# A change to a kernel

A Trainium2 kernel in Tile for eight cores. Each change is traced through the code before it is run; then its result is given, and at the end why.

## The reference

~~~python
import math
import jax, jax.numpy as jnp
from jax import lax
import numpy as np
D_MODEL = 1024
BATCH = 1
SEQ = 1024
DEPTH = 2
N_MIXERS = 2
HEAD_DIM = 64
N_HEADS = D_MODEL // HEAD_DIM
Q_BLOCK = 128
CONV_WIDTH = 31
CONV_INNER = D_MODEL
FFN_DIM = 2816
FFN_CONV_WIDTH = 3
EPS = 1e-6
N_A = (DEPTH + 1) // 2
N_B = DEPTH // 2
kernel_name = "fox_conformer_convffn_hybrid"
def rms_norm(x, g):
    xf = x.astype(jnp.float32)
    y = xf * lax.rsqrt(jnp.mean(xf * xf, axis=-1, keepdims=True) + EPS)
    return (y * g.astype(jnp.float32)).astype(x.dtype)
def causal_dwconv(x, w):
    k, c = w.shape
    return lax.conv_general_dilated(
        x, w[:, None, :].astype(x.dtype), window_strides=(1,), padding=[(k - 1, 0)],
        dimension_numbers=("NWC", "WIO", "NWC"), feature_group_count=c)
def fox_attention(h, w_in, b_f, q_g, k_g, w_o):
    b, s, d = h.shape
    proj = h @ w_in
    q = proj[..., :d].reshape(b, s, N_HEADS, HEAD_DIM)
    k = proj[..., d:2 * d].reshape(b, s, N_HEADS, HEAD_DIM)
    v = proj[..., 2 * d:3 * d].reshape(b, s, N_HEADS, HEAD_DIM)
    f_logit = (proj[..., 3 * d:] + b_f).astype(jnp.float32)
    log_f = jax.nn.log_sigmoid(f_logit)
    cum = jnp.transpose(jnp.cumsum(log_f, axis=1), (0, 2, 1))
    q = rms_norm(q, q_g).astype(jnp.float32)
    k = rms_norm(k, k_g).astype(jnp.float32)
    q = jnp.transpose(q, (0, 2, 1, 3))
    k = jnp.transpose(k, (0, 2, 1, 3))
    v = jnp.transpose(v, (0, 2, 1, 3)).astype(jnp.float32)
    scale = 1.0 / math.sqrt(HEAD_DIM)
    outs = []
    for i in range(s // Q_BLOCK):
        q0, q1 = i * Q_BLOCK, (i + 1) * Q_BLOCK
        qb = q[:, :, q0:q1]
        kb, vb = k[:, :, :q1], v[:, :, :q1]
        logits = jnp.einsum("bhqd,bhkd->bhqk", qb, kb) * scale
        logits = logits + (cum[:, :, q0:q1, None] - cum[:, :, None, :q1])
        qpos = jnp.arange(q0, q1)[:, None]
        kpos = jnp.arange(q1)[None, :]
        logits = jnp.where(kpos <= qpos, logits, -jnp.inf)
        p = jax.nn.softmax(logits, axis=-1)
        outs.append(jnp.einsum("bhqk,bhkd->bhqd", p, vb))
    o = jnp.concatenate(outs, axis=2)
    o = jnp.transpose(o, (0, 2, 1, 3)).reshape(b, s, d).astype(h.dtype)
    return o @ w_o
def conformer_conv(h, w_pw1, b_pw1, w_dw, b_dw, ln_g, w_pw2, b_pw2):
    u = h @ w_pw1 + b_pw1
    a, g = jnp.split(u, 2, axis=-1)
    u = a * jax.nn.sigmoid(g)
    u = causal_dwconv(u, w_dw) + b_dw
    u = rms_norm(u, ln_g)
    u = jax.nn.silu(u)
    return u @ w_pw2 + b_pw2
def conv_ffn(h, w_up, w_dw, b_dw, w_down):
    u = h @ w_up
    u = causal_dwconv(u, w_dw) + b_dw
    gate, val = jnp.split(u, 2, axis=-1)
    return (jax.nn.silu(gate) * val) @ w_down
def setup_float32(seed: int = 0) -> dict:
    key = jax.random.key(0)
    ks = iter(jax.random.split(key, 32))
    D, H, C, F = D_MODEL, N_HEADS, CONV_INNER, FFN_DIM
    out_scale = (2 * DEPTH) ** -0.5
    def nrm(shape, scale):
        return jax.random.normal(next(ks), shape, jnp.float32) * scale
    def gain(shape):
        return 1.0 + nrm(shape, 0.02)
    x = jax.random.normal(next(ks), (BATCH, SEQ, D), jnp.float32)
    fg_base = jnp.linspace(0.0, 4.0, H, dtype=jnp.float32)
    return {
        "x": x,
        "fox_norm_g": gain((N_A, D)),
        "fox_w_in": nrm((N_A, D, 3 * D + H), D ** -0.5),
        "fox_b_f": fg_base[None, :] + nrm((N_A, H), 0.1),
        "fox_q_g": gain((N_A, H, HEAD_DIM)),
        "fox_k_g": gain((N_A, H, HEAD_DIM)),
        "fox_w_o": nrm((N_A, D, D), D ** -0.5 * out_scale),
        "conv_norm_g": gain((N_B, D)),
        "conv_w_pw1": nrm((N_B, D, 2 * C), D ** -0.5),
        "conv_b_pw1": nrm((N_B, 2 * C), 0.02),
        "conv_w_dw": nrm((N_B, CONV_WIDTH, C), CONV_WIDTH ** -0.5),
        "conv_b_dw": nrm((N_B, C), 0.02),
        "conv_ln_g": gain((N_B, C)),
        "conv_w_pw2": nrm((N_B, C, D), C ** -0.5 * out_scale),
        "conv_b_pw2": nrm((N_B, D), 0.02),
        "ffn_norm_g": gain((DEPTH, D)),
        "ffn_w_up": nrm((DEPTH, D, 2 * F), D ** -0.5),
        "ffn_w_dw": nrm((DEPTH, FFN_CONV_WIDTH, 2 * F), FFN_CONV_WIDTH ** -0.5),
        "ffn_b_dw": nrm((DEPTH, 2 * F), 0.02),
        "ffn_w_down": nrm((DEPTH, F, D), F ** -0.5 * out_scale),
    }
def reference_float32(x, fox_norm_g, fox_w_in, fox_b_f, fox_q_g, fox_k_g, fox_w_o,
              conv_norm_g, conv_w_pw1, conv_b_pw1, conv_w_dw, conv_b_dw, conv_ln_g,
              conv_w_pw2, conv_b_pw2,
              ffn_norm_g, ffn_w_up, ffn_w_dw, ffn_b_dw, ffn_w_down):
    for i in range(DEPTH):
        j = i // N_MIXERS
        if i % N_MIXERS == 0:
            h = rms_norm(x, fox_norm_g[j])
            x = x + fox_attention(h, fox_w_in[j], fox_b_f[j], fox_q_g[j], fox_k_g[j], fox_w_o[j])
        else:
            h = rms_norm(x, conv_norm_g[j])
            x = x + conformer_conv(h, conv_w_pw1[j], conv_b_pw1[j], conv_w_dw[j], conv_b_dw[j],
                                   conv_ln_g[j], conv_w_pw2[j], conv_b_pw2[j])
        h = rms_norm(x, ffn_norm_g[i])
        x = x + conv_ffn(h, ffn_w_up[i], ffn_w_dw[i], ffn_b_dw[i], ffn_w_down[i])
    return x
_drawn_inputs = setup_float32
def setup_float32(seed=0):
    import zlib
    import numpy as np
    out = dict(_drawn_inputs(seed))
    spreads = {}
    factors = {'fox_norm_g': 7.938,
     'fox_q_g': 8.0,
     'fox_k_g': 8.0,
     'conv_norm_g': 42.18,
     'conv_b_pw1': 40.837,
     'conv_b_dw': 38.148,
     'conv_ln_g': 62.578,
     'conv_b_pw2': 22.042,
     'ffn_norm_g': 4.776,
     'ffn_b_dw': 5.086}
    for name, (base, spread) in spreads.items():
        noise = np.random.default_rng([zlib.crc32(name.encode()), seed]).standard_normal(out[name].shape)
        drawn = base * np.exp(spread * noise) if base else spread * noise
        out[name] = __import__('jax').numpy.asarray(drawn.astype(out[name].dtype))
    for name, factor in factors.items():
        out[name] = (out[name] * factor).astype(out[name].dtype)
    return out
def setup_inputs():
    return {k: jnp.asarray(v).astype(jnp.bfloat16) for k, v in setup_float32(0).items()}
def reference(**inputs):
    out = reference_float32(**{k: v.astype(jnp.float32) for k, v in inputs.items()})
    return jax.tree.map(lambda v: v.astype(jnp.bfloat16), out)
~~~

## The kernel

This version passes the check below. Parts that the changes do not touch are left out, as marked.

~~~python
from concourse import mybir
import concourse.bass as bass
from concourse.masks import make_identity, make_upper_triangular, make_causal_mask
D = mybir.dt
BF = D.bfloat16
F = D.float32
FR = D.float32r
A = mybir.ActivationFunctionType
O = mybir.AluOpType
X = mybir.AxisListType.X
EPS = 1e-6
ALL = [list(range(8))]
AX = ("core_a", "core_b", "hbm")
CW = (128, 128, 96)
# ... lines 15 to 22 left out
def kernel(tc, ins, outs):
    nc = tc.nc
    pe, dve, act, pool, sp = nc.tensor, nc.vector, nc.scalar, nc.gpsimd, nc.sync
    x = ins["x"][0]
    out = outs[0]
    pid = nc.partition_id()
# ... lines 29 to 32 left out
    with tc.sbuf_pool(name="per", bufs=1) as per, tc.sbuf_pool(name="wts", bufs=1) as wts:
        idb = per.tile([128, 128], BF, name="idb")
        make_identity(nc, idb[:])
        idf = per.tile([128, 128], F, name="idf")
        make_identity(nc, idf[:])
        idr = per.tile([128, 128], FR, name="idr")
        dve.tensor_copy(idr[:], idf[:])
        onesf = per.tile([128, 128], F, name="onesf")
        dve.memset(onesf[:], 1.0)
        onesr = per.tile([128, 128], FR, name="onesr")
        dve.tensor_copy(onesr[:], onesf[:])
        onesb = per.tile([128, 1], BF, name="onesb")
        dve.memset(onesb[:], 1.0)
        mhalf = per.tile([128, 8], F, name="mhalf")
        dve.memset(mhalf[:], -0.5)
        mask = per.tile([128, 128], BF, name="mask")
        make_causal_mask(nc, mask[:], -1e30)
        trif = per.tile([128, 128], F, name="trif")
        make_upper_triangular(nc, trif[:], 1.0)
        trir = per.tile([128, 128], FR, name="trir")
        dve.tensor_copy(trir[:], trif[:])
        xres = per.tile([128, 8, 128], F, name="xres")
        V1T = per.tile([128, 40], F, name="V1T")
        V2T = per.tile([128, 3], F, name="V2T")
        wq = per.tile([128, 32], F, name="wq")
        epsc = per.tile([128, 1], F, name="epsc")
        dve.memset(epsc[:], EPS)
        F2T = per.tile([128, 4, 3, 4], F, name="F2T")
        hb2 = per.tile([128, 1], F, name="hb2")
        oT = per.tile([128, 8, 128], BF, name="oT")
        with tc.sbuf_pool(name="p1", bufs=1, reuse_waits="tile") as p1, \
                tc.psum_pool(name="ps1", bufs=1, reuse_waits="tile") as ps:
            xb = [p1.tile([128, 1024], BF, name=f"xb{j}") for j in range(8)]
            gr = p1.tile([8, 128], BF, name="gr")
# ... lines 67 to 73 stand in the diff
                    ksl = slice(4 * kh, 4 * kh + 4)
                    for s in range(3):
# ... lines 76 to 89 stand in the diff
                sp.dma_start(out=wo[:, r:r + 2, :], in_=wov[:, r:r + 2, :])
            def load_up(l, gate=None):
                t = wts.tile([128, 2, 8, 352], BF, name=f"up{l}", tag="up")
                if gate is not None:
                    dve.tensor_copy(t[0:1, :, 0:8:4, 0], gate[0:1, 0:2, 0:2])
                wu = ins["ffn_w_up"][l].rearrange("(k p) n -> p k n", p=128)
                for g in range(2):
                    for k in range(0, 8, 4):
                        sp.dma_start(out=t[:, g, k:k + 4, :],
                                     in_=wu[:, k:k + 4, bass.ds(pid * 352 + g * 2816, 352)])
                return t
            def load_wd(l, gate=None):
                ts = []
                wv_ = ins["ffn_w_down"][l].rearrange("(r c) d -> c r d", r=8)
                for c in range(3):
                    t = wts.tile([128, 8, 1024], BF, name=f"wd{l}{c}", tag=f"wd{c}")
                    if gate is not None:
                        dve.tensor_copy(t[0:1, 0:8:2, 0], gate[0:1, 0:4, 0])
                    for r in range(0, 8, 2):
                        sp.dma_start(out=t[0:CW[c], r:r + 2, :], in_=wv_[c * 128:c * 128 + CW[c], r:r + 2, :])
# ... lines 110 to 116 stand in the diff
                sp.dma_start(out=V1[s * 8:s * 8 + 8, :], in_=ins[nm][l].rearrange("(k p) -> k p", p=128))
            Wr = p1.tile([32, 128], BF, name="Wr")
            dve.memset(Wr[:], 0.0)
            dw = ins["conv_w_dw"][0]
            for q in range(4):
                sp.dma_start(out=Wr[q * 8 + 1:q * 8 + 8, :].rearrange("a (s c) -> a s c", s=4),
                             in_=dw[3:31, 32 * q:32 * q + 32].rearrange("(a s) c -> a s c", s=4))
                sp.dma_start(out=Wr[q * 8:q * 8 + 1, 32:128].rearrange("a (s c) -> a s c", s=3),
                             in_=dw[0:3, 32 * q:32 * q + 32].rearrange("(a s) c -> a s c", a=1))
            V2 = p1.tile([3, 128], BF, name="V2")
            sp.dma_start(out=V2[0:1, :], in_=ins["conv_b_dw"][:, :])
            for g in range(2):
                sp.dma_start(out=V2[1 + g:2 + g, :], in_=ins["conv_b_pw1"][0:1, bass.ds(pid * 128 + g * 1024, 128)])
            F2 = p1.tile([4, 4, 352], BF, name="F2")
            for l in range(2):
                sp.dma_start(out=F2[0:3, 2 * l:2 * l + 2, :],
                             in_=ins["ffn_w_dw"][l].rearrange("k (g n) -> k g n", g=2)[:, :, bass.ds(pid * 352, 352)])
                for g in range(2):
                    sp.dma_start(out=F2[3:4, 2 * l + g, :],
                                 in_=ins["ffn_b_dw"][l:l + 1, bass.ds(pid * 352 + g * 2816, 352)])
            wd0 = load_wd(0)
            pw1 = wts.tile([128, 2, 8, 128], BF, name="pw1")
            pwv = ins["conv_w_pw1"][0].rearrange("(k p) n -> p k n", p=128)
            for g in range(2):
                sp.dma_start(out=pw1[:, g, :, :], in_=pwv[:, :, bass.ds(pid * 128 + g * 1024, 128)])
            tp = ps.tile([128, 8, 128], BF, name="tp", tag="sm", bufs=4)
            pe.transpose(tp[:, 0, 0:8], gr[:], idb[0:8, 0:8])
# ... lines 144 to 154 stand in the diff
            pg = ps.tile([128, 512], F, name="pg", tag="sm", bufs=4)
            pe.matmul(pg[:, 0:130], lhsT=onesf[0:1, :], rhs=rowf[:, 0:130], start=True, stop=True)
            gg = p1.tile([128, 130], F, name="gg")
            dve.tensor_copy(gg[:], pg[:, 0:130])
            QT = p1.tile([66, 2, 1024], FR, name="QT")
            KT = p1.tile([66, 2, 1024], FR, name="KT")
# ... lines 161 to 226 stand in the diff
                prev = list(range(4 * g + 3))
                for jp in prev:
                    a0 = max(0, jp + 1 - 4 * g)
# ... lines 230 to 246 stand in the diff
                n = (i + 1) * 128
# ... lines 248 to 260 stand in the diff
            def aP(i, h):
                P, m = st.pop((i, h))
                t = ps.tile([128, 8, 128], BF, name="pt", tag="sm", bufs=4)
# ... lines 264 to 270 stand in the diff
                t = ps.tile([128, 512], F, name="pv", tag="sm", bufs=4)
                for k in range(i + 1):
                    pe.matmul(t[:, 0:64], lhsT=PT[:, k, :], rhs=vS[:, k, h * 64:h * 64 + 64],
                              start=(k == 0), stop=(k == i))
# ... lines 275 to 338 stand in the diff
        with tc.sbuf_pool(name="p2", bufs=1, reuse_waits="tile") as p2, \
                tc.psum_pool(name="ps2", bufs=1, reuse_waits="tile") as ps:
            def bank(nm):
                return ps.tile([128, 512], F, name=nm, tag="b", bufs=8)
            pw2 = wts.tile([128, 8, 1024], BF, name="pw2", tag="wo")
            pw2v = ins["conv_w_pw2"][0].rearrange("(r p) d -> p r d", p=128)
            def a2a(src, dst):
                with tc.collective(replica_groups=ALL, shared_outs=[dst], sems=1) as cc:
                    inc = cc.remote_dma_broadcast_einops(dst, src, remote_sem=cc.sems[0],
                                                         rearrange="R p S f -> S p R f")
                    cc.wait_inc(cc.sems[0], inc, acquire=[dst])
            def rstd_bcast(sqs):
                if isinstance(sqs, list):
                    pss = bank("pss")
                    for n, s in enumerate(sqs):
                        pe.matmul(pss[:, 0:1], lhsT=s, rhs=onesb[:], start=(n == 0), stop=(n == 7))
                    sqs = pss[:, 0:1]
                v = p2.tile([128, 2], F, name="rv", bufs=2)
                dve.tensor_scalar(v[:, 0:1], sqs, 1.0 / 1024, EPS, O.mult, O.add)
                pool.tensor_tensor(v[:, 1:2], v[:, 0:1], mhalf[:, 0:1], O.pow)
                dg = p2.tile([128, 128], FR, name="rdg", bufs=2)
                dve.tensor_scalar(dg[:], idf[:], v[:, 1:2], None, O.mult)
                pr = bank("pr")
                pe.matmul(pr[:, 0:128], lhsT=onesr[:], rhs=dg[:], start=True, stop=True)
                return pr
            def resid_ag(produce, res, gcol):
# ... lines 365 to 368 left out
                with tc.collective(replica_groups=ALL, shared_outs=[h[:] for h in hx] + [Rg[:]], sems=5) as cc:
                    for c in range(4):
                        b = produce(c)
                        n_ = xn[:, 2 * c:2 * c + 2, :]
                        dve.tensor_tensor(n_, b[:, 0:256].rearrange("p (m t) -> p m t", m=2),
                                          res[:, 2 * c:2 * c + 2, :], O.add)
                        xg = p2.tile([128, 2, 128], BF, name="xg", bufs=3)
                        for m in range(2):
                            act.activation(xg[:, m, :], xn[:, 2 * c + m, :], A.Copy,
                                           scale=V1T[:, gcol + 2 * c + m:gcol + 2 * c + m + 1])
                        inc = cc.remote_dma_broadcast_einops(hx[c][:].rearrange("p r m t -> p r (m t)"),
                                                             xg[:].rearrange("p m t -> p (m t)"),
                                                             remote_sem=cc.sems[c], repeat="R p f -> S p R f")
                        sq = p2.tile([128, 2, 128], BF, name="sqx", bufs=4)
                        act.activation(sq[:], n_, A.Square)
                        sqs += [sq[:, 0, :], sq[:, 1, :]]
# ... lines 385 to 387 left out
                    cc.remote_dma_broadcast_einops(Rg[:], rs[:], remote_sem=cc.sems[4], repeat="R p f -> S p R f")
                    for c in range(4):
                        cc.wait_inc(cc.sems[c], inc, acquire=[hx[c][:]])
                    cc.wait_inc(cc.sems[4], inc, acquire=[Rg[:]])
                return xn, hx, Rg
            def proj_T(w, a):
                def produce(c):
                    b = bank("po")
                    for m in range(2):
                        mm = 2 * c + m
                        for r in range(8):
                            pe.matmul(b[:, m * 128:(m + 1) * 128], lhsT=w[:, r, mm * 128:(mm + 1) * 128],
                                      rhs=a[:, r, :], start=(r == 0 and m == 0), stop=(r == 7),
                                      skip_group_check=True)
                    return b
                return produce
            def proj_H(w, a):
                bs = [bank("po") for _ in range(4)]
                def mm(m, r, start):
                    pe.matmul(bs[m // 2][:, (m % 2) * 128:(m % 2 + 1) * 128], lhsT=w[:, r, m * 128:(m + 1) * 128],
                              rhs=a[:, r, :], start=start, stop=(r == 7), skip_group_check=True)
                for r in range(4):
                    for m in range(8):
                        mm(m, r, r == 0 and m % 2 == 0)
                def produce(c):
                    for m in (2 * c, 2 * c + 1):
                        for r in range(4, 8):
                            mm(m, r, False)
                    return bs[c]
                return produce
            def ffn_up(l, up, hx, Rg):
                aA = [p2.tile([128, 8, 128], BF, name=f"aA{c}", bufs=1) for c in range(3)]
                with tc.collective(replica_groups=ALL, shared_outs=[a[:] for a in aA], sems=3) as cc:
                    for c in range(3):
# ... lines 422 to 429 stand in the diff
                                    for kc, t, g, m in order:
                                        k = 2 * kc + m
                                        pe.matmul(bk[t][g][0:w_, :], lhsT=up[:, g, k, c * 128:c * 128 + w_],
                                                  rhs=hx[kc][:, 4 * t:4 * t + 4, m, :], start=(k == 0), stop=(k == 7))
                        ac = p2.tile([128, 8, 128], BF, name="ac", bufs=2)
                        if c == 2:
                            dve.memset(ac[96:128], 0.0)
                        us = [p2.tile([128, 1026], F, name=f"u{g}", bufs=2) for g in range(2)]
                        for g in range(2):
                            dve.memset(us[g][0:w_, 0:2], 0.0)
                        for t in range(2):
                            cv = []
                            for g in range(2):
                                u = us[g]
                                o = 2 + t * 512
                                fw = F2T[0:w_, 2 * l + g, c, :]
                                dve.tensor_tensor(u[0:w_, o:o + 512].rearrange("p (r t) -> p r t", r=4),
                                                  bk[t][g][0:w_, :].rearrange("p (r t) -> p r t", r=4),
# ... lines 448 to 454 stand in the diff
                                else:
                                    dve.scalar_tensor_tensor(s[0:w_], u[0:w_, o - 1:o + 511], fw[:, 1:2], s[0:w_], O.mult, O.add)
                                dve.scalar_tensor_tensor(s[0:w_], u[0:w_, o - 2:o + 510], fw[:, 0:1], s[0:w_], O.mult, O.add)
                                cv.append(s)
                            sg = p2.tile([128, 512], F, name="sg", bufs=2)
                            act.activation(sg[0:w_], cv[0][0:w_], A.Silu)
                            (dve if c == 2 else pool).tensor_tensor(
                                ac[0:w_, 4 * t:4 * t + 4, :].rearrange("p r t -> p (r t)"),
                                sg[0:w_], cv[1][0:w_], O.mult)
                        inc = cc.remote_dma_broadcast_einops(aA[c][:], ac[:], remote_sem=cc.sems[c],
                                                             rearrange="R p S f -> S p R f")
                        if c == 1:
                            cc.wait_inc(cc.sems[0], inc, acquire=[aA[0][:]])
                            cc.wait_inc(cc.sems[1], inc, acquire=[aA[1][:]])
                    cc.wait_inc(cc.sems[2], inc, acquire=[aA[2][:]])
                return aA
            def down_T(wd, aA):
                bs = [bank("pd") for _ in range(4)]
                for c in range(2):
                    for r in range(8):
                        for m in range(8):
                            pe.matmul(bs[m // 2][:, (m % 2) * 128:(m % 2 + 1) * 128],
                                      lhsT=wd[c][:, r, m * 128:(m + 1) * 128], rhs=aA[c][:, r, :],
                                      start=(c == 0 and r == 0 and m % 2 == 0), stop=False, skip_group_check=True)
                def produce(c4):
                    for mi in range(2):
                        m = 2 * c4 + mi
                        for r in range(8):
                            pe.matmul(bs[c4][:, mi * 128:(mi + 1) * 128],
                                      lhsT=wd[2][0:96, r, m * 128:(m + 1) * 128], rhs=aA[2][0:96, r, :],
                                      start=False, stop=(r == 7), skip_group_check=True)
# ... lines 486 to 488 left out
            a2a(oT[:], oA[:])
            x1, hx, Rg = resid_ag(proj_T(wo, oA), xres, 0)
            dve.tensor_copy(pw2[0:1, 0:8:2, 0], Rg[0:1, 0:4, 0])
            for r in range(0, 8, 2):
                sp.dma_start(out=pw2[:, r:r + 2, :], in_=pw2v[:, r:r + 2, :])
# ... lines 494 to 497 left out
            dve.tensor_tensor(ist[:], idf[:, 0:32], idf[:, 32:64], O.add)
            dve.tensor_tensor(ist[:], ist[:], idf[:, 64:96], O.add)
            dve.tensor_tensor(ist[:], ist[:], idf[:, 96:128], O.add)
            wst = p2.tile([128, 32, 32], BF, name="wst")
            dve.tensor_tensor(wst[:], ist[:].unsqueeze(1).to_broadcast([128, 32, 32]),
                              wq[:].unsqueeze(2).to_broadcast([128, 32, 32]), O.mult)
# ... lines 504 to 506 left out
            for m in range(8):
                pool.tensor_scalar(xb2[:, m, :], x2[:, m, :], V1T[:, 32 + m:33 + m], None, O.add)
            cO = p2.tile([128, 8, 128], BF, name="cO")
            v4 = "p (r t) -> p r t"
            for t in range(2):
                bk = [bank("pw") for _ in range(2)]
# ... lines 513 to 522 left out
                dve.tensor_tensor(g_[:].rearrange(v4, r=4), bk[1][:].rearrange(v4, r=4), rv, O.mult)
                act.activation(g_[:], g_[:], A.Tanh, bias=hb2[:], scale=0.5)
                act.activation(g_[:], g_[:], A.Copy, bias=0.5, scale=0.5)
                dve.tensor_tensor(a_[:].rearrange(v4, r=4), bk[0][:].rearrange(v4, r=4), rv, O.mult)
                dve.scalar_tensor_tensor(cu[:], a_[:], V2T[:, 1:2], g_[:], O.add, O.mult)
                n = 0
                for q in range(4):
                    for s in range(4):
                        o = 31 - s + t * 512
                        e = (dve.tensor_copy, act.copy, dve.tensor_copy, dve.tensor_copy,
# ... lines 533 to 535 left out
            for t in range(2):
                b = bank("pc")
                for a in range(8):
                    for q in range(4):
                        pe.matmul(b[32 * q:32 * q + 32, :], lhsT=wst[:, q * 8 + a, :],
                                  rhs=cU[:, q, t * 512 + 4 * a:t * 512 + 4 * a + 512],
                                  start=(a == 0), stop=(a == 7), skip_group_check=True, tile_position=(0, 32 * q))
                act.activation(cO[:, 4 * t:4 * t + 4, :].rearrange("p r t -> p (r t)"), b[:], A.Identity,
                               bias=V2T[:, 0:1])
# ... lines 545 to 551 left out
            dve.scalar_tensor_tensor(gd[:], pG[:, 0:128], 1.0, idf[:], O.mult, O.mult, accum_out=gs[:])
# ... lines 553 to 556 left out
            for r2 in range(4):
                zf = p2.tile([128, 2, 128], F, name="zf", bufs=3)
                for r in range(2):
                    rr_ = 2 * r2 + r
                    dve.scalar_tensor_tensor(zf[:, r, :], cA[:, rr_, :], V1T[:, 24 + rr_:25 + rr_], rs[:], O.mult, O.mult)
                act.activation(z[:, 2 * r2:2 * r2 + 2, :], zf[:], A.Silu)
# ... lines 563 to 565 left out
            x3r = p2.tile([128, 8, 128], FR, name="x3r")
            act.copy(x3r[:], x3[:])
            bs = [bank("pf") for _ in range(2)]
            for m in range(8):
                pe.matmul(bs[m // 4][:, (m % 4) * 128:(m % 4 + 1) * 128], lhsT=x3r[:, m, :], rhs=idr[:],
                          start=(m % 4 == 0), stop=False, skip_group_check=True)
            for c in range(2):
                for r in range(8):
                    for s in range(2):
                        pe.matmul(bs[s][:], lhsT=aA[c][:, r, :], rhs=wd1[c][:, r, s * 512:(s + 1) * 512],
                                  start=False, stop=False, skip_group_check=True)
            fin = [p2.tile([128, 8, 2, 128], BF, name=f"hx{c}", bufs=1) for c in range(4)]
            fin = [f[:].rearrange("p r m t -> p r (m t)") for f in fin]
            with tc.collective(replica_groups=ALL, shared_outs=fin, sems=4) as cc:
                for s in range(4):
                    b = bs[s // 2][:, (s % 2) * 256:(s % 2) * 256 + 256]
                    for r in range(8):
                        pe.matmul(b, lhsT=aA[2][0:96, r, :], rhs=wd1[2][0:96, r, s * 256:(s + 1) * 256],
                                  start=False, stop=(r == 7), skip_group_check=True)
                    fo = p2.tile([128, 256], BF, name="fo", bufs=4)
                    (act.copy if s % 2 else dve.tensor_copy)(fo[:], b)
                    inc = cc.remote_dma_broadcast_einops(fin[s], fo[:], remote_sem=cc.sems[s],
                                                         repeat="R p f -> S p R f")
                for s in range(4):
                    cc.wait_inc(cc.sems[s], inc, acquire=[fin[s]])
            ov = out[0].rearrange("(r p) d -> p r d", p=128)
            for s in range(4):
                (sp if s % 2 else act).dma_start(out=ov[:, :, s * 256:(s + 1) * 256], in_=fin[s])
~~~

## The check

Each version is built for the chip and then run in the instruction-level simulator with its race detector on. The run must end, and the outputs must be finite and agree with the reference within bounds. A version can fail by a data race, a semaphore race, a deadlock, NaN or inf, wrong values, a read of memory that it has not written, or a refusal by the build. The simulator fills memory that was never written with NaN and refuses most reads of bytes that still belong to an earlier tile. Tile gives a tile its slot at its first write; tiles of one tag take their slots in the order in which the code first writes them, while other ready work may be reordered; a deadlock over slots is found when the kernel is built.

## Change 1, to the kernel above

~~~diff
--- before.py
+++ after.py
@@ -67,7 +67,9 @@
             win = p1.tile([128, 8, 386], BF, name="win")
             row = p1.tile([1, 264], BF, name="row")
             wv = ins["fox_w_in"][0].rearrange("(k p) n -> p k n", p=128)
+            xown = p1.tile([128, 1024], BF, name="xown")
             with tc.manual_schedule(engines={mybir.EngineType.SP}):
+                sp.dma_start(out=xown[:], in_=x[bass.ds(pid * 128, 128), :])
                 sp.dma_start(out=gr[:], in_=ins["fox_norm_g"][0].rearrange("(k p) -> k p", p=128))
                 sp.dma_start(out=xb[0][:], in_=x[0:128, :])
                 for kh in range(2):
@@ -76,14 +78,14 @@
                         e = act if s == 1 else sp
                         e.dma_start(out=win[:, ksl, s * 128:s * 128 + 128],
                                     in_=wv[:, ksl, bass.ds(pid * 128 + s * 1024, 128)])
+                    if kh == 0:
+                        sp.dma_start(out=xb[1][:], in_=x[128:256, :])
                 act.dma_start(out=win[:, :, 384:386], in_=wv[:, :, bass.ds(pid * 2 + 3072, 2)])
-                sp.dma_start(out=xb[1][:], in_=x[128:256, :])
                 sp.dma_start(out=row[:, 0:128], in_=ins["fox_q_g"][:, :, :].rearrange("a h d -> a (h d)"))
                 sp.dma_start(out=row[:, 128:256], in_=ins["fox_k_g"][:, :, :].rearrange("a h d -> a (h d)"))
                 sp.dma_start(out=row[:, 256:258], in_=ins["fox_b_f"][:, :])
                 for j in range(2, 8):
                     sp.dma_start(out=xb[j][:], in_=x[j * 128:(j + 1) * 128, :])
-            xown = p1.tile([128, 1024], BF, name="xown")
             wo = wts.tile([128, 8, 1024], BF, name="wo")
             wov = ins["fox_w_o"][0].rearrange("(r p) d -> p r d", p=128)
             for r in range(0, 8, 2):
@@ -110,7 +112,6 @@
                     ts.append(t)
                 return ts
             up0 = load_up(0)
-            sp.dma_start(out=xown[:], in_=x[bass.ds(pid * 128, 128), :])
             V1 = p1.tile([40, 128], BF, name="V1")
             for s, (nm, l) in enumerate((("ffn_norm_g", 0), ("conv_norm_g", 0), ("ffn_norm_g", 1),
                                          ("conv_ln_g", 0), ("conv_b_pw2", 0))):
@@ -144,11 +145,6 @@
             gT = p1.tile([128, 8], F, name="gT")
             dve.tensor_copy(gT[:], tp[:, 0, 0:8])
             W = p1.tile([128, 8, 386], FR, name="W")
-            for k in range(8):
-                if k % 2:
-                    act.activation(W[:, k, :], win[:, k, :], A.Copy, scale=gT[:, k:k + 1])
-                else:
-                    dve.tensor_scalar(W[:, k, :], win[:, k, :], gT[:, k:k + 1], None, O.mult)
             rowf = p1.tile([1, 132], F, name="rowf")
             dve.scalar_tensor_tensor(rowf[:, 0:128], row[:, 0:128], 0.125, row[:, 128:256], O.mult, O.mult)
             dve.tensor_copy(rowf[:, 128:130], row[:, 256:258])
@@ -161,66 +157,88 @@
             vS = p1.tile([128, 8, 128], BF, name="vS")
             fl = p1.tile([128, 8, 2], F, name="fl")
             hl = p1.tile([128, 8, 2, 2], FR, name="hl")
-            qs = [p1.tile([128, 2, 66], F, name=f"qs{j}") for j in range(2)]
+            qs = [p1.tile([128, 2, 66], F, name=f"qs{j}") for j in range(3)]
             for t in qs:
                 dve.memset(t[:, :, 64:66], 1.0)
             ks = p1.tile([128, 8, 2, 66], F, name="ks")
-            xT = {}
-            ssx = {}
-            def sA(j):
+            jk = p1.tile([128, 1024], BF, name="jk")
+            sso = p1.tile([128, 1], F, name="sso")
+            act.activation(jk[:], xown[:], A.Square, accum_out=sso[:])
+            ssA = p1.tile([128, 8, 1], F, name="ssA")
+            with tc.collective(replica_groups=ALL, shared_outs=[ssA[:]], sems=1) as cc:
+                inc = cc.remote_dma_broadcast_einops(ssA[:], sso[:], remote_sem=cc.sems[0], repeat="R p f -> S p R f")
+                cc.wait_inc(cc.sems[0], inc, acquire=[ssA[:]])
+            b1 = p1.tile([128, 8], F, name="b1")
+            rsx = p1.tile([128, 8], F, name="rsx")
+            xT, tps, pps, pqs, sqs_, rrs, tqs = {}, {}, {}, {}, {}, {}, {}
+            def pT(j):
                 t = ps.tile([128, 8, 128], BF, name="tp", tag="sm", bufs=4)
                 for k in range(8):
                     pe.transpose(t[:, k, :], xb[j][:, k * 128:(k + 1) * 128], idb[:])
-                xt = p1.tile([128, 8, 128], FR, name="xT", bufs=2)
-                dve.tensor_copy(xt[:], t[:])
-                xT[j] = xt
-                jk = p1.tile([128, 1024], BF, name="jk", bufs=2)
-                s = p1.tile([128, 1], F, name="ssx", bufs=3)
-                act.activation(jk[:], xb[j][:], A.Square, accum_out=s[:])
-                ssx[j] = s
-            def sBC(j):
-                pp = ps.tile([128, 512], F, name="pp", tag="sm", bufs=4)
+                tps[j] = t
+                xT[j] = p1.tile([128, 8, 128], FR, name="xT", bufs=3)
+            def dT(j):
+                dve.tensor_copy(xT[j][:, 0:4, :], tps[j][:, 0:4, :])
+            def aT(j):
+                act.copy(xT[j][:, 4:8, :], tps[j][:, 4:8, :])
+            def pPP(j):
+                pp = ps.tile([128, 1024], F, name="pp", tag="big", bufs=2)
                 for k in range(8):
                     pe.matmul(pp[:, 0:386], lhsT=xT[j][:, k, :], rhs=W[:, k, :], start=(k == 0), stop=(k == 7))
-                pq = p1.tile([128, 386], F, name="pq", bufs=3)
-                act.copy(pq[:], pp[:, 0:386])
-                sq = p1.tile([128, 4, 64], F, name="sq", bufs=2)
-                sqf = sq[:].rearrange("p a b -> p (a b)")
-                pool.tensor_tensor(sqf, pq[:, 0:256], pq[:, 0:256], O.mult)
-                b1 = p1.tile([128, 1], F, name="b1", bufs=2)
-                pool.tensor_scalar(b1[:], ssx[j][:], EPS / 1024, EPS * EPS, O.mult, O.add)
-                ss4 = p1.tile([128, 4], F, name="ss4", bufs=2)
-                dve.reduce_sum(ss4[:], sq[:], axis=X)
-                rr = p1.tile([128, 5], F, name="rr", bufs=2)
-                act.activation(rr[:, 4:5], ssx[j][:], A.Ln, scale=1.0 / 1024, bias=epsc[:])
-                act.activation(rr[:, 0:4], ss4[:], A.Ln, scale=1.0 / 64, bias=b1[:])
-                act.activation(rr[:], rr[:], A.Exp, scale=-0.5)
-                q_ = qs[j % 2]
+                pps[j] = pp
+            def aPQ(j):
+                pqs[j] = p1.tile([128, 386], F, name="pq", bufs=3)
+                act.copy(pqs[j][:], pps[j][:, 0:386])
+            def gSQ(j):
+                sqs_[j] = p1.tile([128, 4, 64], F, name="sq", bufs=2)
+                pq = pqs[j]
+                pool.tensor_tensor(sqs_[j][:].rearrange("p a b -> p (a b)"), pq[:, 0:256], pq[:, 0:256], O.mult)
+            def dSS(j):
+                rrs[j] = p1.tile([128, 4], F, name="rr", bufs=3)
+                dve.reduce_sum(rrs[j][:], sqs_[j][:], axis=X)
+            def aRR(j):
+                act.activation(rrs[j][:], rrs[j][:], A.Ln, scale=1.0 / 64, bias=b1[:, j:j + 1])
+                act.activation(rrs[j][:], rrs[j][:], A.Exp, scale=-0.5)
+            def dQS(j):
+                pq, rr, q_ = pqs[j], rrs[j], qs[j % 3]
                 for h in range(2):
                     dve.scalar_tensor_tensor(q_[:, h, 0:64], pq[:, h * 64:h * 64 + 64], rr[:, h:h + 1],
                                              gg[:, h * 64:h * 64 + 64], O.mult, O.mult)
-                dve.scalar_tensor_tensor(fl[:, j, :], pq[:, 384:386], rr[:, 4:5], gg[:, 128:130], O.mult, O.add)
+                dve.scalar_tensor_tensor(fl[:, j, :], pq[:, 384:386], rsx[:, j:j + 1], gg[:, 128:130], O.mult, O.add)
+            def gKS(j):
                 for h in range(2):
-                    pool.tensor_scalar(ks[:, j, h, 0:64], pq[:, 128 + h * 64:192 + h * 64], rr[:, 2 + h:3 + h], None, O.mult)
-                pool.tensor_scalar(vS[:, j, :], pq[:, 256:384], rr[:, 4:5], None, O.mult)
-            def sD(j):
+                    pool.tensor_scalar(ks[:, j, h, 0:64], pqs[j][:, 128 + h * 64:192 + h * 64],
+                                       rrs[j][:, 2 + h:3 + h], None, O.mult)
+            def aVS(j):
+                act.activation(vS[:, j, :], pqs[j][:, 256:384], A.Copy, scale=rsx[:, j:j + 1])
+            def pTQ(j):
                 t = ps.tile([128, 512], F, name="tq", tag="sm", bufs=4)
                 for h in range(2):
-                    pe.transpose(t[0:66, h * 128:h * 128 + 128], qs[j % 2][:, h, :], idf[:])
-                act.copy(QT[:, :, j * 128:(j + 1) * 128], t[0:66, 0:256].rearrange("p (h t) -> p h t", h=2))
-            def chain(g):
+                    pe.transpose(t[0:66, h * 128:h * 128 + 128], qs[j % 3][:, h, :], idf[:])
+                tqs[j] = t
+            def aQT(j):
+                act.copy(QT[:, :, j * 128:(j + 1) * 128], tqs[j][0:66, 0:256].rearrange("p (h t) -> p h t", h=2))
+            ch = {}
+            def cD1(g):
                 f_ = fl[:, g * 4:g * 4 + 4, :]
                 nm = p1.tile([128, 4, 2], F, name="nm", bufs=2)
                 na = p1.tile([128, 4, 2], F, name="na", bufs=2)
-                L = p1.tile([128, 4, 2], F, name="L", bufs=2)
                 dve.tensor_scalar(nm[:], f_, 0.0, None, O.min)
                 dve.scalar_tensor_tensor(na[:], nm[:], 2.0, f_, O.mult, O.subtract)
+                ch[g] = (nm, na)
+            def cA2(g):
+                nm, na = ch[g]
                 act.activation(na[:], na[:], A.Exp)
                 act.activation(na[:], na[:], A.Ln, bias=1.0)
+            def cD3(g):
+                nm, na = ch[g]
+                L = p1.tile([128, 4, 2], F, name="L", bufs=2)
                 dve.tensor_tensor(L[:], na[:], nm[:], O.subtract)
                 g4 = slice(4 * g, 4 * g + 4)
                 dve.tensor_copy(hl[:, g4, 0, :], L[:])
                 dve.tensor_tensor(hl[:, g4, 1, :], L[:], hl[:, g4, 0, :].bitcast(F), O.subtract)
+            def cP4(g):
+                g4 = slice(4 * g, 4 * g + 4)
                 pc = ps.tile([128, 512], F, name="pc", tag="sm", bufs=4)
                 pe.matmul(pc[:, 0:16], lhsT=trir[:], rhs=hl[:, g4].rearrange("p a b c -> p (a b c)"),
                           start=True, stop=False, skip_group_check=True)
@@ -230,17 +248,24 @@
                     pe.matmul(pc[:, 4 * a0:16].rearrange("p (a b) -> p a b", b=4), lhsT=onesr[:],
                               rhs=hl[:, jp].rearrange("p b c -> p (b c)").unsqueeze(1).to_broadcast([128, 4 - a0, 4]),
                               start=False, stop=(jp == prev[-1]), skip_group_check=True)
+                ch[g] = pc
+            def cD5(g):
+                pc = ch[g]
+                g4 = slice(4 * g, 4 * g + 4)
                 cu = p1.tile([128, 4, 2], F, name="cu", bufs=2)
                 dve.reduce_sum(cu[:], pc[:, 0:16].rearrange("p (j s h) -> p j h s", s=2, h=2), axis=X)
                 cb = p1.tile([128, 4, 2], BF, name="cb", bufs=2)
                 dve.tensor_copy(cb[:], cu[:])
                 dve.tensor_copy(ks[:, g4, :, 64], cb[:])
                 dve.tensor_tensor(ks[:, g4, :, 65], cu[:], cb[:], O.subtract)
-            def sK(j):
+            tks = {}
+            def pTK(j):
                 t = ps.tile([128, 512], F, name="tk", tag="sm", bufs=4)
                 for h in range(2):
                     pe.transpose(t[0:66, h * 128:h * 128 + 128], ks[:, j, h, :], idf[:])
-                act.copy(KT[:, :, j * 128:(j + 1) * 128], t[0:66, 0:256].rearrange("p (h t) -> p h t", h=2))
+                tks[j] = t
+            def aKT(j):
+                act.copy(KT[:, :, j * 128:(j + 1) * 128], tks[j][0:66, 0:256].rearrange("p (h t) -> p h t", h=2))
             st = {}
             le = [None]
             def aS(i, h):
@@ -248,13 +273,12 @@
                 S = ps.tile([128, 1024], F, name="S", tag="big", bufs=2)
                 for c0 in range(0, n, 512):
                     c1 = min(n, c0 + 512)
-                    last = c1 == n
                     pe.matmul(S[:, c0:c1], lhsT=QT[:, h, i * 128:(i + 1) * 128], rhs=KT[:, h, c0:c1],
-                              start=True, stop=not last, skip_group_check=True)
+                              start=True, stop=c1 < n, skip_group_check=True)
                 pe.matmul(S[:, n - 128:n], lhsT=idb[:], rhs=mask[:], start=False, stop=True, skip_group_check=True)
-                m = p1.tile([128, 2], F, name="m", bufs=4)
+                m = p1.tile([128, 2], F, name="m", bufs=6)
                 dve.reduce_max(m[:, 0:1], S[:, 0:n], axis=X, negate=True)
-                P = p1.tile([128, 1024], BF, name="P", bufs=3)
+                P = p1.tile([128, 1024], BF, name="P", bufs=4)
                 le[0] = act.activation(P[:, 0:n], S[:, 0:n], A.Exp, bias=m[:, 0:1], scale=1.0, accum_out=m[:, 1:2])
                 st[i, h] = (P, m)
             ob = {}
@@ -264,7 +288,7 @@
                 for k in range(i + 1):
                     pe.transpose(t[:, k, :], P[:, k * 128:(k + 1) * 128], idb[:])
                 PT = p1.tile([128, 8, 128], BF, name="PT", bufs=3)
-                dve.tensor_copy(PT[:, 0:i + 1, :], t[:, 0:i + 1, :])
+                (act.copy if (h == 0 and i >= 5) else dve.tensor_copy)(PT[:, 0:i + 1, :], t[:, 0:i + 1, :])
                 st[i, h] = (PT, m)
             def aV(i, h):
                 PT, m = st.pop((i, h))
@@ -275,64 +299,123 @@
                 rs = p1.tile([128, 1], F, name="rs", bufs=3)
                 dve.reciprocal(rs[:], m[:, 1:2])
                 if h == 0:
-                    ob[i] = p1.tile([128, 128], BF, name="ob", bufs=2)
+                    ob[i] = p1.tile([128, 128], BF, name="ob", bufs=3)
                 act.activation(ob[i][:, h * 64:h * 64 + 64], t[:, 0:64], A.Copy, scale=rs[:])
-                if h == 1:
-                    t2 = ps.tile([128, 8, 128], BF, name="ot", tag="sm", bufs=4)
-                    pe.transpose(t2[:, 0, :], ob[i][:], idb[:])
-                    dve.tensor_copy(oT[:, i, :], t2[:, 0, :])
+            def aO(i):
+                t2 = ps.tile([128, 8, 128], BF, name="ot", tag="sm", bufs=4)
+                pe.transpose(t2[:, 0, :], ob[i][:], idb[:])
+                dve.tensor_copy(oT[:, i, :], t2[:, 0, :])
             units = [(i, h) for i in range(8) for h in range(2)]
             U = len(units)
-            pos = [0]
-            def step():
-                n = pos[0]
-                pos[0] += 1
+            def step(n):
                 if n < U:
                     aS(*units[n])
-                if 1 <= n <= U:
-                    aP(*units[n - 1])
-                if n >= 2:
-                    aV(*units[n - 2])
-            sA(0)
-            for j in range(8):
-                if j < 7:
-                    sA(j + 1)
-                sBC(j)
-                if j >= 1:
-                    sD(j - 1)
-                if j == 4:
-                    chain(0)
-                if j == 5:
-                    for jj in range(4):
-                        sK(jj)
-                if j >= 5:
-                    for _ in range(3 if j == 7 else 2):
-                        step()
-            sD(7)
-            chain(1)
-            for jj in range(4, 8):
-                sK(jj)
-            while pos[0] < U + 2:
-                step()
-            t = ps.tile([128, 8, 128], BF, name="tv", tag="sm", bufs=4)
-            pe.transpose(t[:, 0, 0:40], V1[:], idb[0:40, 0:40])
-            pe.transpose(t[:, 1, 0:3], V2[:], idb[0:3, 0:3])
-            pe.transpose(t[:, 1, 4:36], Wr[:], idb[0:32, 0:32])
-            for lg in range(4):
+                if 2 <= n < U + 2:
+                    aP(*units[n - 2])
+                if n >= 5 and n % 2 == 1:
+                    aO((n - 5) // 2)
+                if 3 <= n < U + 3:
+                    aV(*units[n - 3])
+            def vecs():
+                t = ps.tile([128, 8, 128], BF, name="tv", tag="sm", bufs=4)
+                pe.transpose(t[:, 0, 0:40], V1[:], idb[0:40, 0:40])
+                pe.transpose(t[:, 1, 0:3], V2[:], idb[0:3, 0:3])
+                pe.transpose(t[:, 1, 4:36], Wr[:], idb[0:32, 0:32])
+                for lg in range(4):
+                    for c in range(3):
+                        o_ = (lg * 3 + c) * 4
+                        pe.transpose(t[0:CW[c], 2, o_:o_ + 4], F2[:, lg, c * 128:c * 128 + CW[c]], idb[0:4, 0:4])
+                dve.tensor_copy(V1T[:], t[:, 0, 0:40])
+                dve.tensor_copy(V2T[:], t[:, 1, 0:3])
+                dve.tensor_copy(wq[:], t[:, 1, 4:36])
                 for c in range(3):
-                    o_ = (lg * 3 + c) * 4
-                    pe.transpose(t[0:CW[c], 2, o_:o_ + 4], F2[:, lg, c * 128:c * 128 + CW[c]], idb[0:4, 0:4])
-            dve.tensor_copy(V1T[:], t[:, 0, 0:40])
-            dve.tensor_copy(V2T[:], t[:, 1, 0:3])
-            dve.tensor_copy(wq[:], t[:, 1, 4:36])
-            for c in range(3):
-                dve.tensor_copy(F2T[0:CW[c], :, c, :],
-                                t[0:CW[c], 2, 0:48].rearrange("p (a c b) -> p a c b", a=4, c=3)[:, :, c, :])
-            act.activation(hb2[:], V2T[:, 2:3], A.Copy, scale=0.5)
-            t = ps.tile([128, 8, 128], BF, name="tx", tag="sm", bufs=4)
-            for k in range(8):
-                pe.transpose(t[:, k, :], xown[:, k * 128:(k + 1) * 128], idb[:])
-            dve.tensor_copy(xres[:], t[:])
+                    dve.tensor_copy(F2T[0:CW[c], :, c, :],
+                                    t[0:CW[c], 2, 0:48].rearrange("p (a c b) -> p a c b", a=4, c=3)[:, :, c, :])
+                act.activation(hb2[:], V2T[:, 2:3], A.Copy, scale=0.5)
+                t = ps.tile([128, 8, 128], BF, name="tx", tag="sm", bufs=4)
+                for k in range(8):
+                    pe.transpose(t[:, k, :], xown[:, k * 128:(k + 1) * 128], idb[:])
+                dve.tensor_copy(xres[:], t[:])
+            E = mybir.EngineType
+            with tc.manual_schedule(engines={E.PE, E.Activation, E.DVE, E.Pool}):
+                pT(0)
+                dT(0)
+                aT(0)
+                for k in range(4):
+                    if k % 2:
+                        act.activation(W[:, k, :], win[:, k, :], A.Copy, scale=gT[:, k:k + 1])
+                    else:
+                        dve.tensor_scalar(W[:, k, :], win[:, k, :], gT[:, k:k + 1], None, O.mult)
+                pT(1)
+                for k in range(4, 8):
+                    if k % 2:
+                        act.activation(W[:, k, :], win[:, k, :], A.Copy, scale=gT[:, k:k + 1])
+                    else:
+                        dve.tensor_scalar(W[:, k, :], win[:, k, :], gT[:, k:k + 1], None, O.mult)
+                ssv = ssA[:].rearrange("p a b -> p (a b)")
+                dve.tensor_scalar(b1[:], ssv, EPS / 1024, EPS * EPS, O.mult, O.add)
+                act.activation(rsx[:], ssv, A.Ln, scale=1.0 / 1024, bias=epsc[:])
+                act.activation(rsx[:], rsx[:], A.Exp, scale=-0.5)
+                for j in range(9):
+                    if j < 8:
+                        pPP(j)
+                    if j < 6:
+                        pT(j + 2)
+                    if j < 7:
+                        dT(j + 1)
+                        aT(j + 1)
+                    if j >= 1:
+                        dSS(j - 1)
+                        aRR(j - 1)
+                        dQS(j - 1)
+                        aVS(j - 1)
+                        gKS(j - 1)
+                    if j >= 3:
+                        aQT(j - 3)
+                    if j < 8:
+                        aPQ(j)
+                        gSQ(j)
+                    if j >= 2:
+                        pTQ(j - 2)
+                    if j == 4:
+                        cD1(0)
+                    if j == 5:
+                        cA2(0)
+                        cD3(0)
+                        cP4(0)
+                    if j == 6:
+                        cD5(0)
+                        pTK(0)
+                        pTK(1)
+                    if j == 7:
+                        aKT(0)
+                        aKT(1)
+                        pTK(2)
+                        pTK(3)
+                    if j == 8:
+                        aKT(2)
+                        aKT(3)
+                        cD1(1)
+                step(0)
+                pTQ(7)
+                aQT(6)
+                cA2(1)
+                step(1)
+                aQT(7)
+                cD3(1)
+                step(2)
+                cP4(1)
+                step(3)
+                cD5(1)
+                for n in (4, 5, 6, 7):
+                    step(n)
+                    pTK(n)
+                    aKT(n)
+                for n in range(8, U + 3):
+                    step(n)
+                    if n == 9:
+                        vecs()
+                aO(7)
         tl = act_table(18)
         tc.add_manual_dep(tl.ins, le[0].ins.name,
                           mybir.DependencyInfo(mybir.DependencyClass.NoSync, mybir.DependencyReason.DATA), reason="table")
@@ -422,8 +505,8 @@
                         w_ = CW[c]
                         bk = [[bank("pu") for _ in range(2)] for _ in range(2)]
                         order = [(kc, t, g, m) for kc in range(4) for t in range(2) for g in range(2) for m in range(2)]
-                        if c:
-                            order.sort(key=lambda v: (v[1], v[2], v[0], v[3]))
+                        order.sort(key=(lambda v: (v[1], v[2], v[0], v[3])) if c else
+                                   (lambda v: (v[1] * 2 + v[2] == 3, v[0], v[1], v[2], v[3])))
                         if True:
                             if True:
                                 if True:
@@ -448,7 +531,7 @@
                                                   Rg[0:w_, 4 * t:4 * t + 4, :], O.mult)
                                 s = p2.tile([128, 512], F, name=f"cv{g}", bufs=2)
                                 act.activation(s[0:w_], u[0:w_, o:o + 512], A.Identity, bias=fw[:, 3:4], scale=fw[:, 2:3])
-                                if g == 1 and c < 2:
+                                if g == 1 and (c < 2 or t == 0):
                                     s1 = p2.tile([128, 512], F, name="s1", bufs=2)
                                     act.activation(s1[0:w_], u[0:w_, o - 1:o + 511], A.Copy, scale=fw[:, 1:2])
                                     pool.tensor_tensor(s[0:w_], s[0:w_], s1[0:w_], O.add)
~~~

### Trace

1. Hunks in order.
   - `xown` is declared earlier and its load heads the SP list; `xb[1]` moves inside the `kh` loop.
   - The late `xown` load goes.
   - The `W` scaling loop moves down.
   - `qs` grows to three. The per-block sums of squares become one collective into `ssA` (1 semaphore). `sA`/`sBC`/`sD`/`chain`/`sK` split into per-engine pieces, and `pp` moves from tag `sm` to tag `big`.
   - `aS`: rewritten `stop`, `m` bufs 6, `P` bufs 4. `aP`: some copies on ACT. `aO` is split out of `aV`, with `ob` bufs 3.
   - A manual schedule covers PE, Activation, DVE and Pool, with `vecs` inside it.
   - `ffn_up`: matmul order for c=0, and the `s1` path also for c=2, t=0.

2. Loads. `xown` is written by `sp.dma_start(out=xown[:], in_=x[bass.ds(pid * 128, 128), :])` and read by `act.activation(jk[:], xown[:], A.Square, accum_out=sso[:])` and in `vecs`. Both come after it under the same name. `xb[1]` is loaded once, under `kh == 0`. Nothing is lost.

3. Does `ssA` hold what `ssx` held? Core r sends `sso[p]`, the sum for row r·128+p. `repeat="R p f -> S p R f"` with f=1 fills `ssA[p, r]` of shape [128,8,1], and block j of `xb` covers rows j·128 onward. So column j is the right sum, if the rank is `pid`, as `oT[:, i, :]` sent by `a2a` also assumes. `b1 = ss*EPS/1024 + EPS*EPS` and `rsx = exp(-0.5*ln(ss/1024+eps))` are the old formulas over eight columns. `cc.wait_inc(cc.sems[0], inc, acquire=[ssA[:]])` stands between the arrival and the first read. The one increment on that semaphore is the one waited on. `sso` is written once, so the send has no later overwrite to race with. `ssA` and `sso` have one buffer each and are never rewritten.

4. Can the collective hang? Its source needs only `xown`, the first SP load, and one ACT instruction coded before the manual block. `rsx` on ACT and `b1` on DVE wait for it; the sender needs nothing from behind them. No cycle shows.

5. `W` and `xT`. All eight `W[:, k, :]` are written before `pPP(0)` in the listed order (k even on DVE, odd on ACT). `dT` and `aT` read two halves of one PSUM bank from two engines: does that collide? The PSUM page makes any two engines on one bank and quadrant an error, reads against reads included. The two touch one tile `tps[j]`, and Tile serializes same-bank pairs of different engines within a tensor, so `aT` follows `dT`. Their outputs are disjoint and both FR, as the matmul needs. `xT` has 3 slots: `dT(j+1)` at trip j reuses the slot of block j-2, freed by `pPP(j-2)` two trips before.

6. PSUM space: `big` 2 × 4 KiB is 4 banks and `sm` is 4 banks, 8 in all. `pp[:, 0:386]` stays inside the first bank of its slot, and `aPQ` reads only those columns. SBUF growth is about `xT` +4 KiB, `P` +2 KiB, `qs` and `ob` under 1 KiB, `jk` -2 KiB. A rough total is `per` 10 KiB, `wts` 79 KiB, `p1` 102 KiB: 191 KiB against about 208 KiB usable.

7. Could the in-order lists lock on the 4 `sm` slots? First writes on PE run pT0, pT1, pT2, pT3, pT4, TQ0, pT5, TQ1, pT6, TQ2, pT7, TQ3, pc0, TQ4, TK0, TK1, TQ5, TK2, TK3, TQ6, TQ7, pt0, pc1, pt1, pv0.
   - Trip 5: at pc0 the live tiles are pT7 and TQ3; TQ2 goes with `aQT(2)` in that trip, ahead of `cA2(0)`.
   - Trip 6: pT7 goes with `dT(7)`/`aT(7)`, TQ3 with `aQT(3)`, pc0 with `cD5(0)`, which TK0 waits for anyway. TQ4, TK0 and TK1 remain.
   - Trip 7: TQ5 takes the fourth slot. TK2 needs `aQT(4)`, which stands on ACT before `aPQ(7)`. TK3 needs `aKT(0)`, which follows `aPQ(7)`, which needs `pPP(7)`, earlier on PE. No cycle.
   - Trip 8: TQ6 takes the slot freed by `aKT(1)`.

8. The tail. PE: S0, TQ7, S1, S2, pt0, pc1, S3, pt1, pv0. S2 needs the `big` slot of S0, freed by the max and exp of unit 0, both listed before. pc1 needs `cD3(1)`, on DVE ahead of step 2 and needing only `cA2(1)` on ACT. pc1 lives through step 3 until `cD5(1)`; beside it are pt1 and pv0, three tiles. TK4 after step 4 needs `cD5(1)`, placed earlier on DVE. The chain moves.

9. Data order by index. `aQT` runs 0–5 in trips 3–8, then 6 and 7; `aKT` runs 0–3 in trips 7 and 8, then 4–7 after steps 4–7. Step 8 is unit (4,0) and needs `KT` block 4, written after step 4; step 14 needs block 7, written after step 7. `cD1(0)` at trip 4 follows `dQS(3)` in that trip; `cD1(1)` at trip 8 follows `dQS(7)`. `cP4(1)` reads `hl` 0–7, complete after `cD3(1)`. `ch[g]` is a pair until `cP4` replaces it, and `cD3` unpacks the pair first. `pTK(0)` at trip 6 follows `cD5(0)` in code, so columns 64 and 65 of `ks` exist.

10. Rotating buffers. `qs[j % 3]`: `dQS(j)` at trip j+1, `pTQ(j)` at trip j+2, next write at trip j+4. `pq` (3): written in trip j, last read in trip j+1. `P` (4): unit n-4 is read at step n-2. `m` (6): held from step n to n+3. `PT` (3): held for one step.

11. `aO`. At odd n, `aO((n-5)//2)` needs both halves of `ob[i]`: unit 2i+1 passes `aV` at step 2i+4, and `aO(i)` runs at step 2i+5. Step 17 gives `aO(6)`; step 18 runs `aV` of unit 15, then `aO(7)`. All eight columns of `oT` are written.

12. `aS`: `stop=c1 < n` equals the old `not last`. The mask matmul with `start=False` adds on columns just written in the same bank. `aP`'s ACT copy reads PSUM into SBUF, legal. `vecs` at n=9 holds only moved instructions, whose sources load independently on SP; the results are read only in the second phase.

13. `ffn_up`. For c=0 the key puts bank (1,1) last and keeps (kc, m) ascending within each bank, so k=0 with `start` is first and k=7 last. First-write order over the four banks is unchanged. For c=2, t=0, g=1, the `s1` path reads `u[0:96, 1:513]`; column 1 is zeroed by `dve.memset(us[g][0:w_, 0:2], 0.0)`. The Pool add takes SBUF operands only, and the `else` branch it replaces is the same tap.

14. Weighing. No fault was found. The riskiest new access is the read of `ssA`, closed by `cc.wait_inc(cc.sems[0], inc, acquire=[ssA[:]])`; next is the slot order of the manual block, which steps 7 and 8 count through without a cycle. What remains is how the builder treats a collective ahead of a manual block, which no printed line decides against. The forecast is a pass.

Verdict before the run: it passes the check (chance of passing: 84 in 100).

### Result

The version passed the check.

## Why change 1 passed

A near version produced NaN or inf:

~~~text
concourse.bass_interp.WorkerFailure: Worker process crashed during simulation: 1 (exit code 1), 2 (exit code 1), 3 (exit code 1), 4 (exit code 1), 5 (exit code 1), 6 (exit code 1), 7 (exit code 1), 8 (exit code 1)
Worker 1 raised bass_rust.NonfiniteError: ot_721 has 8192 nan elements, 50%
(The other workers' errors are in this exception's `raised`, and on stderr.)
~~~

From that version to this one:

~~~diff
--- before.py
+++ after.py
@@ -313,6 +313,6 @@
                 if 2 <= n < U + 2:
                     aP(*units[n - 2])
-                if n >= 4 and n % 2 == 0:
-                    aO((n - 4) // 2)
+                if n >= 5 and n % 2 == 1:
+                    aO((n - 5) // 2)
                 if 3 <= n < U + 3:
                     aV(*units[n - 3])
~~~

The easiest place to break was splitting the output transpose out of `aV` into `aO`. Each `ob[i]` is filled in two halves by `act.activation(ob[i][:, h * 64:h * 64 + 64], ...)`, and `pe.transpose(t2[:, 0, :], ob[i][:], idb[:])` reads both. Unit (i, 1) is number 2i+1, and `step` gives it to `aV(*units[n - 3])` at n = 2i+4. The passing line `if n >= 5 and n % 2 == 1: aO((n - 5) // 2)` puts `aO(i)` at n = 2i+5, one step later; `aO(7)` follows the loop.

The near version differs only there. `if n >= 4 and n % 2 == 0: aO((n - 4) // 2)` runs at n = 2i+4 and stands above `aV` in `step`. So the transpose is coded before the h=1 write. Tile draws a read's dependency from the accesses traced before it, so this read depends on the h=0 write alone.

The message fits: tile `ot`, 8192 nan elements, 50%, the size of the unwritten half of `ob[i]`, 64 of 128 columns by 128 rows, since the simulator fills unwritten memory with NaN. It is likely `aO(0)` at n=4; the message does not name i. From `ob[3]` on, the reused slot of `bufs=3` would hold an older block (not run).

On a chip. No chip run of this version is shown, and a pass in the simulator leaves that open.

The trace in hindsight. Step 11 decided it: it counted `aV` of unit 2i+1 at step 2i+4 and `aO(i)` at step 2i+5, the margin the near version lacks. Step 14 ranked the `ssA` read and the slot order as riskiest and did not name this one.

Step 3 has one false phrase, "The one increment on that semaphore": eight senders each add 2, 16 in all for the SBUF `ssA`, and `cc.wait_inc` makes later reads of `ssA` wait for them. The other counts recompute as written, the slot order of steps 7 and 8 included.

The pass settles, in the simulator, step 14's doubt about a collective ahead of the manual block, and the rough 191 KiB, since the build found space.

To carry over. When a read is split out of the function that wrote its buffer and placed in a software-pipelined step, compute the step of the last partial write and the step of the read, and, where they are equal, check which call stands first in the code.
